# A change to a kernel

A Trainium2 kernel in raw Bass. Each change is traced through the code before it is run; then its result is given, and at the end why.

## The inputs

From the reference program:

~~~python
D_MODEL = 1024
BATCH = 1
SEQ = 512
DEPTH = 2
HEAD_DIM = 64
SWA_Q_HEADS = 8
SWA_KV_HEADS = 2
SWA_GROUP = SWA_Q_HEADS // SWA_KV_HEADS
SWA_WINDOW = 128
MOBA_HEADS = 8
MOBA_BLOCK = 256
MOBA_TOPK = 3
MOBA_Q_CHUNK = 128
HGRN_HEADS = 8
HGRN_DK = D_MODEL // HGRN_HEADS
HGRN_DV = D_MODEL // HGRN_HEADS
HGRN_WIDTH = HGRN_HEADS * HGRN_DK
HGRN_CHUNK = 64
D_FF = 2816
N_EVEN = (DEPTH + 1) // 2
N_ODD = DEPTH // 2
DEEPNORM_ALPHA = (2 * DEPTH) ** 0.25
DEEPNORM_BETA = (8 * DEPTH) ** -0.25
FFN_RES_WEIGHT = 0.5
LN_EPS = 1e-5
RMS_EPS = 1e-6
ATTN_SCALE = HEAD_DIM ** -0.5
SWA_Q_W = SWA_Q_HEADS * HEAD_DIM
SWA_KV_W = SWA_KV_HEADS * HEAD_DIM
MOBA_W = MOBA_HEADS * HEAD_DIM
EVEN_SPLITS = (SWA_Q_W, SWA_Q_W + SWA_KV_W, SWA_Q_W + 2 * SWA_KV_W,
               SWA_Q_W + 2 * SWA_KV_W + MOBA_W, SWA_Q_W + 2 * SWA_KV_W + 2 * MOBA_W)
EVEN_IN_WIDTH = SWA_Q_W + 2 * SWA_KV_W + 3 * MOBA_W
EVEN_OUT_WIDTH = SWA_Q_W + MOBA_W
_drawn_inputs = setup_inputs
def setup_inputs(seed: int = 0) -> dict:
    key = jax.random.key(seed)
    ks = jax.random.split(key, 13)
    f32 = jnp.float32
    def nrm(k, shape, scale):
        return jax.random.normal(k, shape, f32) * scale
    return {
        "x": nrm(ks[0], (BATCH, SEQ, D_MODEL), 1.0),
        "ffn_w1": nrm(ks[1], (DEPTH, 2, D_MODEL, D_FF), D_MODEL ** -0.5),
        "ffn_w3": nrm(ks[2], (DEPTH, 2, D_MODEL, D_FF), D_MODEL ** -0.5),
        "ffn_w2": nrm(ks[3], (DEPTH, 2, D_FF, D_MODEL), D_FF ** -0.5 * DEEPNORM_BETA),
        "ln_g": 1.0 + nrm(ks[4], (DEPTH, 3, D_MODEL), 0.02),
        "ln_b": nrm(ks[5], (DEPTH, 3, D_MODEL), 0.02),
        "attn_w_in": nrm(ks[6], (N_EVEN, D_MODEL, EVEN_IN_WIDTH), D_MODEL ** -0.5),
        "attn_sinks": nrm(ks[7], (N_EVEN, SWA_Q_HEADS), 1.0),
        "attn_w_out": nrm(ks[8], (N_EVEN, EVEN_OUT_WIDTH, D_MODEL), EVEN_OUT_WIDTH ** -0.5 * DEEPNORM_BETA),
        "hgrn_w_in": nrm(ks[9], (N_ODD, D_MODEL, 4 * HGRN_WIDTH), D_MODEL ** -0.5),
        "hgrn_norm_g": 1.0 + nrm(ks[10], (N_ODD, HGRN_DV), 0.02),
        "hgrn_w_out": nrm(ks[11], (N_ODD, HGRN_WIDTH, D_MODEL), HGRN_WIDTH ** -0.5 * DEEPNORM_BETA),
        "hgrn_lower_bounds": nrm(ks[12], (DEPTH, HGRN_WIDTH), 0.1),
    }
def setup_inputs(seed=0):
    import zlib
    import numpy as np
    out = dict(_drawn_inputs(seed))
    spreads = {}
    factors = {'attn_sinks': 8.0, 'hgrn_norm_g': 23.349, 'hgrn_lower_bounds': 8.0}
    for name, (base, spread) in spreads.items():
        noise = np.random.default_rng([zlib.crc32(name.encode()), seed]).standard_normal(out[name].shape)
        drawn = base * np.exp(spread * noise) if base else spread * noise
        out[name] = __import__('jax').numpy.asarray(drawn.astype(out[name].dtype))
    for name, factor in factors.items():
        out[name] = (out[name] * factor).astype(out[name].dtype)
    return out
~~~

## The kernel

This version passes the check below. Parts that the changes do not touch are left out, as marked.

~~~python
import numpy as np
import concourse.bass as bass
from concourse import mybir
from contextlib import ExitStack
F32 = mybir.dt.float32
F32R = mybir.dt.float32r
ALU = mybir.AluOpType
ACT = mybir.ActivationFunctionType
AX = mybir.AxisListType
P = 128
D = 1024
T = 512
DFF = 2816
NT = T // P
DC = D // P
GW = 256
NG = DFF // GW
SLAB = 2048
RING = 3
HALF = D // 2
# ... lines 21 to 27 left out
HALF_CHUNK = 64
FREE_AT_START = 4
HD = 64
# ... lines 31 to 36 left out
NP = 4
# ... lines 38 to 40 left out
PRODUCTS = ["P1", "P2", "P6", "P5", "P7", "P3", "P4"]
LEFT = {"P1": "A11", "P2": "A12", "P3": "S4", "P4": "A22", "P5": "S1", "P6": "S2", "P7": "S3"}
RIGHT = {"P1": "B11", "P2": "B21", "P3": "B22", "P4": "T4", "P5": "T1", "P6": "T2", "P7": "T3"}
LEFT_USER = {LEFT[name]: name for name in LEFT}
RIGHT_USER = {RIGHT[name]: name for name in RIGHT}
RIGHT_HALF = {RIGHT[name]: i % 2 for i, name in enumerate(PRODUCTS)}
# ... lines 47 to 80 left out
def mixer_schedule(kind):
# ... lines 82 to 84 left out
    steps = []
    if kind == "attn":
        steps += [("scores", 0)] + fill(1) + [("scores", 1)] + fill(1)
        for u in range(UNITS[4]):
            steps.append(("turn_probs", u))
            if u + 2 < UNITS[4]:
                steps.append(("scores", u + 2))
            steps += fill(FILLS[u][0])
            if u in TURN_OUT_AT:
                steps.append(("turn_out", TURN_OUT_AT[u]))
            steps += [("values", u)] + fill(FILLS[u][1])
        return steps + [("turn_out", 3)] + fill(2)
    for g in range(4):
        own = [("level", g, a) for a in range(0 if g == 0 else 2, 8)] + [("turn_keys", g), ("updates", g)]
        n = 4 * len(MIXER_SLABS[kind][1][g]) - 4
        for at, step in enumerate(own):
            steps += [step] + fill(n * (at + 1) // len(own) - n * at // len(own))
        steps.append(("outputs", g))
        if g < 3:
            steps.append(("level", g + 1, 0))
        steps += fill(1) + [("norm", g)] + fill(1)
        if g < 3:
            steps.append(("level", g + 1, 1))
        steps += fill(2) + [("turn_out", g)] if g < 3 else [("turn_out", g)] + fill(2)
    return steps
def splits(plan, urgent, reach):
    out = {}
    for at, step in enumerate(plan):
        if step[0] == "quarter" and step[2] == 3:
            near = [i for i in range(at + 1, min(at + 1 + reach, len(plan))) if plan[i][0] in urgent]
            out.setdefault(near[0] if near else at, []).append(step[1] + RING)
# ... lines 116 to 125 left out
def decay_at(m):
    return 2 * T - 4 * T // m
def build_trunk(nc, x_in, w1, w3, w2, ln_g, ln_b, aw_in, sinks, aw_out, hw_in, hnorm, hw_out, lbs_in, out,
# ... lines 129 to 133 left out
    slot_of, spare_slot, free = {}, {}, [0, 1, 2]
    for n, ph in enumerate(phases):
        s0 = bases[n][0]
        if ph[0] == "ffn":
            spare_slot[n] = free[2]
            for i in range(FFN_RING):
                slot_of[s0 + i] = free[i] if i < RING else free[1 - i % 2] if i < UPS else free[(i + 1 - UPS) % RING - 2]
        else:
            for i in range(SIZES[ph[0]][0]):
                slot_of[s0 + i] = free[i % RING]
            n_ = SIZES[ph[0]][0] % RING
            free = free[n_:] + free[:n_]
    before = [[p[0] for p in phases[:n] if p[0] != "ffn"] for n in range(len(phases))]
    block_base = [sum(mixer_blocks(kind) for kind in kinds) for kinds in before]
    out_base = [8 * len(kinds) for kinds in before]
    with ExitStack() as ctx:
        def sb(name, shape, dt=F32):
            return ctx.enter_context(nc.sbuf_tensor(name, shape, dt))
        def sem(name):
            return ctx.enter_context(nc.semaphore(name))
        raw = sb("raw", [P, RING, SLAB])
        w_hi = sb("w_hi", [P, RING, SLAB], F32R)
        w_lo = sb("w_lo", [P, RING, SLAB], F32R)
        x = sb("x", [P, NT, D])
        xt_hi = sb("xt_hi", [P, DC, T], F32R)
        xt_lo = sb("xt_lo", [P, DC, T], F32R)
# ... lines 160 to 167 left out
        gate = sb("gate", [P, 2, T])
        hid = sb("hid", [P, 2, T])
        h_hi = sb("h_hi", [P, 2, T], F32R)
        h_lo = sb("h_lo", [P, 2, T], F32R)
        psum = ctx.enter_context(nc.psum_tensor("psum", [P, 8 * T], F32))
        bank = [psum[:, i * T:(i + 1) * T] for i in range(8)]
        with ExitStack() as ffn_only:
# ... lines 175 to 178 left out
            hid_odd = over("hid_odd", [P, 2, T])
            left_sum1 = over("left_sum1", [P, 2, T // 2])
            a_hi = over("a_hi", [P, 5, 2, T // 2], F32R)
            a_lo = over("a_lo", [P, 5, 2, T // 2], F32R)
# ... lines 183 to 196 left out
        q_t = cut(2, 2, T)
        k_swa = cut(2, T)
        k_moba = cut(2, 2, T)
        v_swa = cut(NT, P)
        v_moba = cut(2, NT, GW)
        probs = cut(2, 8 * P)
        probs_t = cut(2, 8 * P)
        att_out_even = cut(NT, GW)
        dist_swa = cut(7 * P)
        dist_moba = [cut(3 * P), cut(3 * P), cut(4 * P)]
        att_out = [att_out_even, gate[:].rearrange("p j t -> p (j t)").rearrange("p (t n) -> p t n", n=GW)]
        cursor[0] = 0
        decay = cut(2, 2, T)
        qp = cut(2, 2, T)
        ks = cut(2, 2, T)
        values = cut(2, NT, GW)
        out_gate = cut(2, NT, GW)
        block_decay = cut(2 * T)
        squares = block_decay[:, 0:2 * T].rearrange("p (a b) -> p a b", b=P)
        within = cut(2, T)
        within_halves = within.rearrange("p h t -> p (h t)").rearrange("p (x i t) -> p x i t", i=2, t=HALF_CHUNK)
        keys_tok = cut(2, T)
        normed = keys_tok.rearrange("p h n -> p (h n)").rearrange("p (t n) -> p t n", n=GW)
        state = cut(2, 3, P)
        sig_pos, sig_neg = gate, hid
        def last_h(part, j):
            return part[:, 2 * j:2 * j + 2, T // 2:T]
        neg_max = sb("neg_max", [P, 3, 4])
        sums = sb("sums", [P, 4, 4])
# ... lines 226 to 248 left out
        ident_zeroed = sem("ident_zeroed")
        consts_ready = sem("consts_ready")
        raw_landed = [sem(f"raw_landed{i}") for i in range(RING)]
        hi_ready = sem("hi_ready")
        lo_ready = sem("lo_ready")
        up1_done = sem("up1_done")
        up3_done = sem("up3_done")
        gate_done = sem("gate_done")
        hid_done = sem("hid_done")
        h_hi_done = sem("h_hi_done")
        h_lo_done = sem("h_lo_done")
        y_done = sem("y_done")
        first_down_of_two = sem("first_down_of_two")
        even_landed = sem("even_landed")
        odd_landed = sem("odd_landed")
        left_summed = sem("left_summed")
        right_summed = sem("right_summed")
        left_hi_ready = sem("left_hi_ready")
        left_lo_ready = sem("left_lo_ready")
        right_hi_ready = sem("right_hi_ready")
        right_lo_ready = sem("right_lo_ready")
        product_done = sem("product_done")
        product_added = sem("product_added")
        kept_combined = sem("kept_combined")
        y_added = sem("y_added")
        par_loaded = [sem(f"par_loaded{i}") for i in range(2)]
        stat_done = sem("stat_done")
        var_ready = sem("var_ready")
        rstd_ready = sem("rstd_ready")
        centred = sem("centred")
        scaled = sem("scaled")
        ln_done = sem("ln_done")
        turn_done = sem("turn_done")
        xt_hi_done = sem("xt_hi_done")
        xt_lo_done = sem("xt_lo_done")
        out_stored = sem("out_stored")
        small_loaded = sem("small_loaded")
        lb_turned = sem("lb_turned")
        lb_exp = sem("lb_exp")
        set_up = sem("set_up")
        masks_step = sem("masks_step")
        proj_done = sem("proj_done")
        proj_kept = sem("proj_kept")
        kv_halves = sem("kv_halves")
        kv_copied = [sem(f"kv_copied{i}") for i in range(2)]
        scores_done = sem("scores_done")
# ... lines 295 to 318 left out
        def product_count(f, p, name, t=1):
            return 14 * (NP * f + p) + 2 * PRODUCTS.index(name) + t + 1
        def added_count(f, p, name, i):
            return N_ADDED * (NP * f + p) + ADDED[name] + i
        def left_count(f, p, name):
            return 7 * (NP * f + p) + LEFT_ORDER.index(name) + 1
        def right_count(f, p, name):
            return 7 * (NP * f + p) + RIGHT_ORDER.index(name) + 1
        def left_sum_count(f, p, name):
            return 4 * (NP * f + p) + LEFT_SUMS.index(name) + 1
        def right_sum_count(f, p, name):
            return 4 * (NP * f + p) + RIGHT_SUMS.index(name) + 1
        raw_free, w_free, raw_loads = {}, {}, {}
        last_raw, last_w, n_loads = {}, {}, [0] * RING
        for n, ph in enumerate(phases):
# ... lines 334 to 336 left out
            for i, name in enumerate(names):
                s, slot = s0 + i, slot_of[s0 + i]
                if name is None and i == UPS:
                    last_raw[slot] = right_lo_ready, right_count(f, NP - 1, "T2")
                    last_w[slot] = product_done, product_count(f, NP - 1, "P4")
                raw_free[s], w_free[s] = last_raw.get(slot), last_w.get(slot)
                n_loads[slot] += 1
                raw_loads[s] = 16 * n_loads[slot]
                last_raw[slot] = lo_ready, s + 1
                if name is None and (i < UPS or i == UPS + 1):
                    g = min(i // 2, NG - 1)
                    last_w[slot] = (up3_done if i % 2 or i > UPS else up1_done, 2 * (NG * f + g) + 2)
                elif name is None and i == UPS + 2:
                    last_w[slot] = first_down_of_two, f + 1
                    downs += 1
                elif name is None or name[0] == "down":
                    last_w[slot] = y_done, 8 * (downs + 1)
                    downs += name is not None
                else:
                    blocks += 2
                    last_w[slot] = proj_done, blocks
        def left_parts(name):
            k = LEFT_SLOT[name]
            if k < 2:
                return [part[:].rearrange("p j t -> p (j t)")[:, k * T:(k + 1) * T].rearrange("p (j t) -> p j t", j=2)
                        for part in (h_hi, h_lo)]
            return a_hi[:, k - 2], a_lo[:, k - 2]
        def left_source(name):
            first, second = slice(0, T // 2), slice(T // 2, T)
            return {"A11": hid[:, :, first], "A21": hid[:, :, second], "A12": hid_odd[:, :, first],
                    "A22": hid_odd[:, :, second], "S1": left_sum1[:], "S2": hid[:, :, first],
                    "S3": hid[:, :, second], "S4": hid_odd[:, :, first]}[name]
        def right_parts(n, name):
            cols = slice(RIGHT_HALF[name] * SLAB // 2, (RIGHT_HALF[name] + 1) * SLAB // 2)
            return [part[:, spare_slot[n], cols].rearrange("p (c n) -> p c n", c=2) for part in (w_hi, w_lo)]
# ... lines 372 to 377 left out
        def right_free(f, p, name):
            at = PRODUCTS.index(RIGHT_USER[name])
            if at >= 2:
                return product_done, product_count(f, p, PRODUCTS[at - 2])
            if p:
                return product_done, product_count(f, p - 1, ("P4", "P3")[at])
            return up1_done, 2 * (NG * f + 1) + 2
        LAST_BANKS = bank[4:8] + bank[0:4]
# ... lines 386 to 389 left out
        def _(sp):
            def load_slab(s, src):
                if raw_free[s]:
                    sp.wait_ge(*raw_free[s])
                dst = raw[:, slot_of[s], :]
                sp.dma_start(dst.rearrange("p (c n) -> p c n", n=src.shape[-1]), src).then_inc(raw_landed[slot_of[s]], 16)
            def load_even(n, f, p, src):
                if p:
                    sp.wait_ge(right_lo_ready, right_count(f, p - 1, "T2"))
                else:
                    sp.wait_ge(lo_ready, bases[n][0] + 3)
                sp.dma_start(raw[:, spare_slot[n], :].rearrange("p (c n) -> p c n", n=D), src).then_inc(even_landed, 16)
            def load_odd(n, f, p, src):
                if p:
                    sp.wait_ge(right_lo_ready, right_count(f, p - 1, "T4"))
# ... lines 405 to 413 left out
            def up_slab(w, g):
                return w[:, g * GW:(g + 1) * GW].rearrange("(c p) n -> p c n", p=P)
            def down_slab(w, g):
                return w[g * GW:(g + 1) * GW, :].rearrange("(c p) n -> p c n", p=P)
            def load_x(t):
                sp.dma_start(x[:, t, :], x_in[0, t * P:(t + 1) * P, :]).then_inc(x_loaded[t], 16)
            def load_x_half(t, half, landed):
                cols = slice(half * HALF, (half + 1) * HALF)
                sp.dma_start(x[:, t, cols], x_in[0, t * P:(t + 1) * P, cols]).then_inc(landed, 16)
            def load_first_half(half, src, landed):
                dst = raw[:, 0, half * SLAB // 2:(half + 1) * SLAB // 2]
                sp.dma_start(dst.rearrange("p (c n) -> p c n", n=GW),
                             src[:, half * DC // 2:(half + 1) * DC // 2, :]).then_inc(landed, 16)
# ... lines 427 to 432 left out
            for n, (kind, wi, _, _) in enumerate(phases):
                s0 = bases[n][0]
                if kind == "ffn":
# ... lines 436 to 457 left out
                    for p in range(NP):
# ... lines 459 to 487 left out
            for half in range(2):
                cols = slice(half * HALF, (half + 1) * HALF)
                sp.wait_ge(ln_done, NT * last_phase + NT + half)
                sp.dma_start(out[0, (NT - 1) * P:T, cols], x[:, NT - 1, cols]).then_inc(out_stored, 16)
            sp.wait_ge(out_stored, 16 * (NT + 1))
        @block.gpsimd
        def _(pool):
# ... lines 495 to 499 left out
            steps = [0]
            def then(op):
                op.then_inc(masks_step, 1)
                steps[0] += 1
                pool.wait_ge(masks_step, steps[0])
# ... lines 505 to 514 left out
            def attention_tables():
                for table, tiles in [(dist_swa, SWA_UNITS[0] + SWA_UNITS[1])] + list(zip(dist_moba, MOBA_UNITS)):
                    at = 0
# ... lines 518 to 527 left out
            def low(s):
                pool.wait_ge(hi_ready, s + 1)
                for part in range(4):
                    cols = slice(part * SLAB // 4, (part + 1) * SLAB // 4)
                    op = pool.tensor_tensor(w_lo[:, slot_of[s], cols], raw[:, slot_of[s], cols],
                                            w_hi[:, slot_of[s], cols].bitcast(F32), ALU.subtract)
                op.then_inc(lo_ready, 1)
# ... lines 535 to 544 left out
            pool.wait_ge(lo_ready, 2)
# ... lines 546 to 586 left out
        def _(act):
            def high(s):
                act.wait_ge(raw_landed[slot_of[s]], raw_loads[s])
                if w_free[s]:
                    act.wait_ge(*w_free[s])
                act.activation(w_hi[:, slot_of[s], :], raw[:, slot_of[s], :], ACT.Copy).then_inc(hi_ready, 1)
# ... lines 593 to 598 left out
            def gates(G):
                for j in range(2):
                    act.wait_ge(up1_done, 2 * G + j + 1)
                    if G:
                        act.wait_ge(hid_done, 2 * (G - 1) + j + 1)
                    act.activation(gate[:, j, :], bank[j][:], ACT.Silu).then_inc(gate_done, 1)
            def left_high(f, p, name):
                if p:
                    act.wait_ge(product_done, product_count(f, p - 1, LEFT_USER[name]))
                if name[0] == "S":
                    act.wait_ge(left_summed, left_sum_count(f, p, name))
                else:
                    act.wait_ge(hid_done, 2 * (NG * f + 2 * p + (name != "A11")) + 2)
                act.activation(left_parts(name)[0], left_source(name), ACT.Copy).then_inc(left_hi_ready, 1)
            def right_high(n, f, p, name):
# ... lines 614 to 616 left out
                else:
                    act.wait_ge(even_landed if name[1] == "1" else odd_landed, 16 * (NP * f + p + 1))
                act.activation(right_parts(n, name)[0], right_source(n, name), ACT.Copy).then_inc(right_hi_ready, 1)
            def hid_high(src, G, used, count):
                for j in range(2):
                    act.wait_ge(hid_done, 2 * G + j + 1)
# ... lines 623 to 638 left out
            act.activation(w_hi[:, 0, 0:SLAB // 2], raw[:, 0, 0:SLAB // 2], ACT.Copy).then_inc(hi_half_ready, 1)
            first_turn_high(1)
            act.wait_ge(raw_landed[0], 16)
            act.activation(w_hi[:, 0, SLAB // 2:SLAB], raw[:, 0, SLAB // 2:SLAB], ACT.Copy).then_inc(hi_ready, 1)
# ... lines 643 to 683 left out
            def exponentials(u):
                pair, tiles, _, _ = attention_unit(u)
                act.wait_ge(neg_max_ready, u + 1)
                at = 0
# ... lines 688 to 702 left out
            def turned_out_high(outs, K, last):
                for j in range(2):
                    act.wait_ge(out_turned, outs + j + 1)
# ... lines 706 to 711 left out
            for n, (kind, _, _, _) in enumerate(phases):
                s0, K0, H0 = bases[n]
                if kind == "ffn":
# ... lines 715 to 754 left out
                    for j in range(2):
                        act.wait_ge(hid_done, 2 * (G0 + NG))
# ... lines 757 to 761 left out
                else:
                    slabs, plan = mixer_slabs(kind), mixer_schedule(kind)
                    block, outs = block_base[n], out_base[n]
# ... lines 765 to 802 left out
        def _(dve):
            def turn_low(turn, t):
                for b in range(2):
                    dve.wait_ge(xt_hi_done, 8 * turn + 2 * t + b + 1)
                    part = (slice(None), slice(4 * b, 4 * b + 4), slice(t * P, (t + 1) * P))
                    dve.tensor_tensor(xt_lo[part], bank[4 + 2 * (t % 2) + b].rearrange("p (c n) -> p c n", n=P),
                                      xt_hi[part].bitcast(F32), ALU.subtract).then_inc(xt_lo_done, 1)
            def hiddens(G):
                dst = (hid, hid_odd)[G % NG % 2]
                for j in range(2):
                    dve.wait_ge(gate_done, 2 * G + j + 1)
                    dve.wait_ge(up3_done, 2 * G + j + 1)
                    dve.tensor_tensor(dst[:, j, :], bank[2 + j][:], gate[:, j, :], ALU.mult).then_inc(hid_done, 1)
# ... lines 816 to 820 left out
            def left_sum(f, p, name):
                a, b, op, sum_of = {"S1": ("A21", "A22", ALU.add, None), "S3": ("A11", "A21", ALU.subtract, None),
                                    "S2": ("S1", "A11", ALU.subtract, "S1"), "S4": ("A12", "S2", ALU.subtract, "S2")}[name]
                dve.wait_ge(hid_done, 2 * (NG * f + 2 * p + 1) + 2)
# ... lines 825 to 827 left out
            def left_low(f, p, name):
                dve.wait_ge(left_hi_ready, left_count(f, p, name))
                hi, lo = left_parts(name)
                dve.tensor_tensor(lo, left_source(name), hi.bitcast(F32), ALU.subtract).then_inc(left_lo_ready, 1)
            def right_sum(n, f, p, name):
                a, b, op, sum_of = {"T3": ("B22", "B12", ALU.subtract, None), "T2": ("T3", "B11", ALU.add, "T3"),
                                    "T1": ("B12", "B11", ALU.subtract, None), "T4": ("B21", "T2", ALU.subtract, "T2")}[name]
                dve.wait_ge(even_landed, 16 * (NP * f + p + 1))
                dve.wait_ge(odd_landed, 16 * (NP * f + p + 1))
# ... lines 837 to 839 left out
            def right_low(n, f, p, name):
                dve.wait_ge(right_hi_ready, right_count(f, p, name))
                hi, lo = right_parts(n, name)
                dve.tensor_tensor(lo, right_source(n, name), hi.bitcast(F32), ALU.subtract).then_inc(right_lo_ready, 1)
# ... lines 844 to 846 left out
            def add_product(f, p, name, b0, targets, weight):
                for t in range(2):
                    dve.wait_ge(product_done, product_count(f, p, name, t))
                    for i, (row, half) in enumerate(targets):
                        if (row, t, half) in added_at:
                            dve.wait_ge(product_added, added_at[row, t, half])
                        added_at[row, t, half] = added_count(f, p, name, t * len(targets) + i + 1)
                        dve.scalar_tensor_tensor(out=x_piece(row, t, half), in0=bank[b0 + t][:], scalar=weight / ALPHA,
                                                 in1=x_piece(row, t, half), op0=ALU.mult,
                                                 op1=ALU.add).then_inc(product_added, 1)
            def keep_product(f, p, name, b0, kept, weight):
                for t in range(2):
                    dve.wait_ge(product_done, product_count(f, p, name, t))
                    if p == 0:
                        op = dve.tensor_scalar(kept[:, t, :], bank[b0 + t][:], weight / ALPHA, None, ALU.mult)
                    else:
                        dve.wait_ge(product_added, added_count(f, p - 1, name, t + 1))
                        op = dve.scalar_tensor_tensor(out=kept[:, t, :], in0=bank[b0 + t][:], scalar=weight / ALPHA,
                                                      in1=kept[:, t, :], op0=ALU.mult, op1=ALU.add)
                    op.then_inc(product_added, 1)
            combined = [0]
            def combine_kept(f):
# ... lines 869 to 871 left out
                dve.wait_ge(product_added, added_count(f, NP - 1, "P6", 2))
# ... lines 873 to 877 left out
                for row, half in ((0, 1), (1, 0), (1, 1)):
                    for t in range(2):
                        dve.wait_ge(product_added, added_at[row, t, half])
# ... lines 881 to 929 left out
            def keep_heads(u):
# ... lines 931 to 941 left out
                for i in range(2):
                    cols = slice((of_group + i) * HD, (of_group + i + 1) * HD)
# ... lines 944 to 954 left out
            def level(g, a):
                q_, k_, par = qp[:, g % 2], ks[:, g % 2], g % 2
                dve.wait_ge(level_done, 8 * g + a + 1)
                if a == 0:
                    for i in range(2):
                        rows = slice(i * HALF_CHUNK, (i + 1) * HALF_CHUNK)
# ... lines 961 to 983 left out
                else:
                    n_ = HALF_CHUNK // (2 * m)
                    for i in range(2):
                        rows = slice(i * HALF_CHUNK, (i + 1) * HALF_CHUNK)
# ... lines 988 to 1025 left out
            def last_down_and_norm(n, K, weight):
# ... lines 1027 to 1053 left out
                def normalise_halves(t):
                    dve.wait_ge(rstd_ready, NT * n + t + 1)
                    for half in range(2):
                        cols = slice(half * HALF, (half + 1) * HALF)
                        dve.scalar_tensor_tensor(out=x[:, t, cols], in0=x[:, t, cols], scalar=rstd[:, t:t + 1],
                                                 in1=lnb[:, cols], op0=ALU.mult, op1=ALU.add).then_inc(ln_done, 1)
# ... lines 1060 to 1092 left out
            def first_low(s):
                dve.wait_ge(hi_ready, s + 1)
                dve.tensor_tensor(w_lo[:, s, :], raw[:, s, :], w_hi[:, s, :].bitcast(F32),
                                  ALU.subtract).then_inc(lo_ready, 1)
            def first_turn_low(b):
                for t in range(2):
                    dve.wait_ge(xt_hi_done, 2 * b + t + 1)
                    part = (slice(None), slice(4 * b, 4 * b + 4), slice(t * P, (t + 1) * P))
                    dve.tensor_tensor(xt_lo[part], bank[4 + 2 * t + b].rearrange("p (c n) -> p c n", n=P),
                                      xt_hi[part].bitcast(F32), ALU.subtract).then_inc(xt_lo_done, 1)
            def first_low_half(half, ready, done):
                dve.wait_ge(ready, 1)
                cols = slice(half * SLAB // 2, (half + 1) * SLAB // 2)
                dve.tensor_tensor(w_lo[:, 0, cols], raw[:, 0, cols], w_hi[:, 0, cols].bitcast(F32),
                                  ALU.subtract).then_inc(done, 1)
# ... lines 1108 to 1110 left out
            first_low_half(1, hi_ready, lo_ready)
# ... lines 1112 to 1132 left out
            for n, (kind, _, _, weight) in enumerate(phases):
                s0, K0, H0 = bases[n]
                if kind == "ffn":
                    G0 = NG * ffn_index[n]
# ... lines 1137 to 1140 left out
                    for p in range(NP):
# ... lines 1142 to 1146 left out
                        if p:
                            add_product(fi, p - 1, "P4", 4, [(1, 0)], weight)
# ... lines 1149 to 1154 left out
                        keep_product(fi, p, "P1", 4, kept1, weight)
                        add_product(fi, p, "P2", 6, [(0, 0)], weight)
# ... lines 1157 to 1159 left out
                        if p < NP - 1:
# ... lines 1161 to 1163 left out
                        keep_product(fi, p, "P6", 4, kept6, weight)
                        right_low(n, fi, p, "T3")
                        add_product(fi, p, "P5", 6, [(0, 1), (1, 1)], weight)
                        right_low(n, fi, p, "B22")
                        if p == NP - 1:
                            combine_kept(fi)
                        add_product(fi, p, "P7", 4, [(1, 0), (1, 1)], weight)
                        add_product(fi, p, "P3", 6, [(0, 1)], weight)
                        right_low(n, fi, p, "T4")
                        if p < NP - 1:
                            right_low(n, fi, p + 1, "B21")
                    hiddens(G0 + NG - 2)
                    add_product(fi, NP - 1, "P4", 4, [(1, 0)], weight)
                    dve.wait_ge(product_added, N_ADDED * NP * (fi + 1))
# ... lines 1178 to 1180 left out
                    hiddens(G0 + NG - 1)
                    for j in range(2):
                        dve.wait_ge(h_hi_done, 2 * (H0 + 2) + j + 1)
                        dve.tensor_tensor(last_h(xt_lo, j), hid[:, j, :].rearrange("p (c n) -> p c n", c=2),
                                          last_h(xt_hi, j).bitcast(F32), ALU.subtract).then_inc(h_lo_done, 1)
                    last_down_and_norm(n, K0 + 1, weight)
                else:
                    slabs, plan = mixer_slabs(kind), mixer_schedule(kind)
                    banks = bank[0:2] if kind == "attn" else bank[6:8]
                    outs = out_base[n]
                    if kind == "attn":
                        dve.wait_ge(masks_step, MASK_STEPS + TABLE_STEPS)
                    if kind == "hgrn":
                        dve.memset(within_halves[HALF_CHUNK:P, :, 0, :], 0.0)
                        decays_and_keys(0, 0, block_base[n])
                        decays_and_keys(0, 1, block_base[n])
                    for step in plan:
# ... lines 1198 to 1218 left out
                        elif step[0] == "turn_out":
                            for j in range(2):
                                dve.wait_ge(h_hi_done, 2 * (H0 + step[1]) + j + 1)
                                src, high_, low_ = bank[4 + j], h_hi[:, j, :], h_lo[:, j, :]
                                if step[1] == 3:
                                    src, high_, low_ = (src.rearrange("p (c n) -> p c n", c=2), last_h(xt_hi, j),
                                                        last_h(xt_lo, j))
# ... lines 1226 to 1228 left out
        def _(pe):
            def three(out_, w, xs, first, last):
                pe.matmul(out_, w[0], xs[0], start=first, stop=False)
                pe.matmul(out_, w[0], xs[1], start=False, stop=False)
                return pe.matmul(out_, w[1], xs[0], start=False, stop=last)
            def features(out_, slot, j, tok, first_slab=False):
                for c in range(DC):
                    if first_slab and c == DC // 2:
                        pe.wait_ge(lo_ready, 1)
                        pe.wait_ge(xt_lo_done, 4)
                    cols = slice(c * GW + j * P, c * GW + (j + 1) * P)
                    mm = three(out_, (w_hi[:, slot, cols], w_lo[:, slot, cols]),
                               (xt_hi[:, c, tok], xt_lo[:, c, tok]), c == 0, c == DC - 1)
                return mm
            def turn(turn_no, t):
                if t >= 2:
                    pe.wait_ge(xt_lo_done, 8 * turn_no + 2 * (t - 1))
                if turn_no:
                    pe.wait_ge(ln_done, NT * (turn_no - 1) + t + 1)
                else:
                    pe.wait_ge(x_loaded[t], 16)
                for b in range(2):
                    for c in range(4):
# ... lines 1252 to 1262 stand in the diff
                pe.wait_ge(left_lo_ready, left_count(f, p, LEFT[name]))
# ... lines 1264 to 1277 stand in the diff
                    pe.transpose(bank[1][:, 0:P], ident[:], ident[:])
            def begin(n, first_two):
                K = bases[n][1]
                if n == 0:
                    for b in range(2):
                        for t in range(2):
                            pe.wait_ge((x_half_loaded, x_loaded)[b][t], 16)
                            for c in range(4):
                                mm = pe.transpose(bank[4 + 2 * t + b][:, c * P:(c + 1) * P],
                                                  x[:, t, (4 * b + c) * P:(4 * b + c + 1) * P], ident[:])
                            mm.then_inc(turn_done, 1)
                        keep_clock((12, 8)[b])
                    pe.wait_ge(lo_half_ready, 1)
                    pe.wait_ge(xt_lo_done, 2)
                else:
                    if phases[n - 1][0] != "ffn":
                        turn(n, 0)
                        turn(n, 1)
                    pe.wait_ge(lo_ready, bases[n][0] + 1)
                    pe.wait_ge(y_added, FREE_AT_START + 8 * K - 2)
                    if phases[n - 1][0] != "ffn":
# ... lines 1299 to 1301 left out
                pe.wait_ge(lo_ready, bases[n][0] + 2)
# ... lines 1303 to 1317 left out
            def left_operand(c, t, last):
                if last:
                    in_half = slice(t % 2 * P, t % 2 * P + P)
                    return last_h(xt_hi, c)[:, t // 2, in_half], last_h(xt_lo, c)[:, t // 2, in_half]
                return h_hi[:, c, t * P:(t + 1) * P], h_lo[:, c, t * P:(t + 1) * P]
            def down_quarter(s, K, H, t, banks, last=False):
                slot = slot_of[s]
                if t == 0:
                    pe.wait_ge(lo_ready, s + 1)
                    pe.wait_ge(h_lo_done, 2 * H + 2)
                for k in (2 * t, 2 * t + 1):
# ... lines 1329 to 1331 left out
                    for c in range(2):
                        cols = slice(c * D + half * HALF, c * D + (half + 1) * HALF)
                        mm = three(banks[k % len(banks)][:], left_operand(c, t, last),
                                   (w_hi[:, slot, cols], w_lo[:, slot, cols]), c == 0, c == 1)
                    mm.then_inc(y_done, 1)
            def last_downs(n, s, K, H):
                def part(which, tiles):
                    slot = slot_of[s + which]
                    for t in tiles:
                        for half in range(2):
                            for c in range(2):
                                cols = slice(c * D + half * HALF, c * D + (half + 1) * HALF)
                                mm = three(LAST_BANKS[2 * t + half][:], left_operand(c, t, which == 1),
                                           (w_hi[:, slot, cols], w_lo[:, slot, cols]),
                                           which == 0 and c == 0, which == 1 and c == 1)
                            if which:
                                mm.then_inc(y_done, 1)
                    return mm
                pe.wait_ge(lo_ready, s + 1)
# ... lines 1351 to 1353 left out
                pe.wait_ge(lo_ready, s + 2)
# ... lines 1355 to 1363 left out
            def token_tiles(out_, slot, tiles, n_, first_col):
                for t in tiles:
                    at = t * n_ % T
                    tok = slice(t * P, (t + 1) * P)
                    for c in range(DC):
                        cols = slice(c * GW + first_col, c * GW + first_col + n_)
                        mm = three(out_[:, at:at + n_], (xt_hi[:, c, tok], xt_lo[:, c, tok]),
                                   (w_hi[:, slot, cols], w_lo[:, slot, cols]), c == 0, c == DC - 1)
                return mm
            def mixer_first_two(s0, slabs):
                def first_two(s, half, tiles):
                    for j in tiles:
                        out_ = bank[proj_bank(s, j)]
                        if slabs[s][0] == "kv" and j == 1:
                            mm = token_tiles(out_, slot_of[s0 + s], [2 * half, 2 * half + 1], P, P)
                        else:
                            tok = slice(half * T // 2, (half + 1) * T // 2)
                            mm = features(out_[:, tok], slot_of[s0 + s], j, tok)
                        if half:
                            mm.then_inc(proj_done, 1)
                return first_two
            def ffn_first_two(s0):
                def first_two(s, half, tiles):
                    tok = slice(half * T // 2, (half + 1) * T // 2)
                    for j in tiles:
                        mm = features(bank[2 * s + j][:, tok], slot_of[s0 + s], j, tok,
                                      s0 + s + half + j == 0)
                        if half:
                            mm.then_inc((up1_done, up3_done)[s], 1)
                return first_two
            def projected(s, name, quarter, block):
                slot = slot_of[s]
                j, half = divmod(quarter, 2)
                if quarter == 0:
                    pe.wait_ge(lo_ready, s + 1)
# ... lines 1399 to 1402 left out
                if not token_major:
                    for c in range(4 * half, 4 * half + 4):
                        cols = slice(c * GW + j * P, c * GW + (j + 1) * P)
                        mm = three(out_, (w_hi[:, slot, cols], w_lo[:, slot, cols]),
                                   (xt_hi[:, c, :], xt_lo[:, c, :]), c == 0, c == DC - 1)
                else:
                    mm = token_tiles(out_, slot, [2 * j + half], GW, 0)
                if half == 1:
                    mm.then_inc(proj_done, 1)
            def scores(u, blocks_needed):
# ... lines 1413 to 1420 left out
                at = 0
                for tile, keys in tiles:
                    for i in range(2):
                        rows = slice(i * HD, (i + 1) * HD)
                        kt = k_swa[rows, g, :] if pair < 4 else k_moba[rows, g % 2, pair % 2, :]
                        mm = pe.matmul(psum[:, (2 + i) * T + at:(2 + i) * T + at + len(keys) * P],
                                       q_t[rows, g % 2, pair % 2, tile * P:(tile + 1) * P],
                                       kt[:, keys[0] * P:(keys[-1] + 1) * P], start=True, stop=True)
                    at += len(keys) * P
                mm.then_inc(scores_done, 1)
            def turn_probs(u, H):
# ... lines 1432 to 1438 left out
                for b in range(blocks):
                    mm = pe.transpose(psum[:, 4 * T + b * P:4 * T + (b + 1) * P],
                                      probs[:, u % 2, b * P:(b + 1) * P], ident[:])
                mm.then_inc(probs_turned, 1)
            def weigh_values(u, blocks_needed):
# ... lines 1444 to 1450 left out
                for i in range(2):
                    head = 2 * pair + i
                    for tile, keys in tiles:
                        for key in keys:
                            v_ = v_swa[:, key, (head // 4) * HD:(head // 4 + 1) * HD] if head < 8 else \
                                v_moba[:, (head // 4) % 2, key, (head % 4) * HD:(head % 4 + 1) * HD]
                            mm = pe.matmul(bank[6 + i][:, tile * HD:(tile + 1) * HD],
# ... lines 1458 to 1460 left out
                if ends:
                    mm.then_inc(head_done, 1)
            def level_products(g, a, blocks_needed):
# ... lines 1464 to 1471 left out
                for x_ in range(8):
                    h, c = divmod(x_, 4)
                    for i in range(1 if m == HALF_CHUNK else 2):
                        keys = slice(c * P + i * HALF_CHUNK, c * P + (i + 1) * HALF_CHUNK)
                        if a == 0:
                            n_, rhs = HALF_CHUNK, qp[:, g % 2, h, keys]
                        elif m == HALF_CHUNK:
                            n_, rhs = HALF_CHUNK, qp[:, g % 2, h, c * P + m:(c + 1) * P]
                        else:
                            n_ = HALF_CHUNK // 2
                            rhs = qp[:, g % 2, h, keys].rearrange("p (b two e) -> p b two e", two=2, e=m)[:, :, 1, :]
                        out_ = bank[2 + a % 2][i * HALF_CHUNK:(i + 1) * HALF_CHUNK, x_ * n_:(x_ + 1) * n_]
                        mm = pe.matmul(out_, ks[:, g % 2, h, keys], rhs, start=True, stop=True)
                mm.then_inc(level_done, 1)
            def turn_keys(g, H):
# ... lines 1487 to 1489 left out
                for h in range(2):
                    for c in range(4):
                        mm = pe.transpose(bank[4 + h][:, c * P:(c + 1) * P], ks[:, g % 2, h, c * P:(c + 1) * P], ident[:])
                    mm.then_inc(keys_turned, 1)
            def updates(g, blocks_needed):
# ... lines 1495 to 1497 left out
                for h in range(2):
                    for c in range(3):
                        mm = pe.matmul(bank[2 + h][:, c * P:(c + 1) * P], keys_tok[:, h, c * P:(c + 1) * P],
                                       values[:, g % 2, c, h * P:(h + 1) * P], start=True, stop=True)
                mm.then_inc(updates_done, 1)
            def outputs(g):
                pe.wait_ge(states_ready, g + 1)
                for c in range(4):
                    for h in range(2):
                        out_ = bank[4 + c // 2][:, (c % 2) * GW + h * P:(c % 2) * GW + (h + 1) * P]
                        chunk = slice(c * P, (c + 1) * P)
                        mm = pe.matmul(out_, within[:, h, chunk], values[:, g % 2, c, h * P:(h + 1) * P],
                                       start=True, stop=c == 0)
                        if c:
                            mm = pe.matmul(out_, qp[:, g % 2, h, chunk], state[:, h, c - 1, :], start=False, stop=True)
                    if c % 2:
                        mm.then_inc(outputs_done, 1)
            def turn_out(src):
                for j in range(2):
                    for t in range(NT):
                        mm = pe.transpose(bank[4 + j][:, t * P:(t + 1) * P], src[:, t, j * P:(j + 1) * P], ident[:])
                    mm.then_inc(out_turned, 1)
            pe.wait_ge(consts_ready, 2)
            for n, (kind, _, _, _) in enumerate(phases):
                s0, K0, H0 = bases[n]
                if kind == "ffn":
                    G0 = NG * ffn_index[n]
                    begin(n, ffn_first_two(s0))
                    fi = ffn_index[n]
                    up(s0 + 2, G0 + 1, up1_done, gate_done, 0)
                    up(s0 + 3, G0 + 1, up3_done, hid_done, 2)
                    for p in range(NP):
                        G = G0 + 2 * p + 2
                        up(s0 + 4 * p + 4, G, up1_done, gate_done, 0)
                        product(n, fi, p, "P1", 4)
                        product(n, fi, p, "P2", 6)
                        up(s0 + 4 * p + 5, G, up3_done, hid_done, 2)
                        product(n, fi, p, "P6", 4)
                        product(n, fi, p, "P5", 6)
                        up(s0 + 4 * p + 6, G + 1, up1_done, gate_done, 0)
                        product(n, fi, p, "P7", 4)
                        product(n, fi, p, "P3", 6)
                        up(s0 + 4 * p + 7, G + 1, up3_done, hid_done, 2)
                        product(n, fi, p, "P4", 4)
                    G = G0 + NG - 1
                    up(s0 + UPS - 1, G, up1_done, gate_done, 0)
                    pe.wait_ge(product_added, N_ADDED * NP * (fi + 1))
                    down(s0 + UPS, K0, H0)
                    up(s0 + UPS + 1, G, up3_done, hid_done, 2)
                    last_downs(n, s0 + UPS + 2, K0 + 1, H0 + 2)
                else:
                    slabs, plan = mixer_slabs(kind), mixer_schedule(kind)
                    banks = bank[0:2] if kind == "attn" else bank[6:8]
                    first = block_base[n]
                    block = first + 4
                    turned = outs = 0
                    begin(n, mixer_first_two(s0, slabs))
                    for step in plan:
                        what, g = step[0], step[1]
                        if what == "quarter":
                            name, group = slabs[step[1]]
                            if name == "down":
                                if step[2] == 0 and kind == "attn":
                                    pe.wait_ge(proj_kept, block)
                                down_quarter(s0 + step[1], K0 + group, H0 + group, step[2], banks)
                            else:
                                if kind == "attn" and step[2] == 0:
                                    downs = sum(x[0] == "down" for x in slabs[:step[1]])
# ... lines 1566 to 1571 left out
                        elif what == "turn_probs":
                            turn_probs(step[1], H0 + outs)
# ... lines 1574 to 1587 left out
                        elif kind == "attn":
# ... lines 1589 to 1592 left out
                            outs += 1
# ... lines 1594 to 1596 left out
                    for t in range(NT):
                        down_quarter(s0 + len(slabs) - 1, K0 + 3, H0 + 3, t, LAST_BANKS, last=True)
_INS = ["x", "ffn_w1", "ffn_w3", "ffn_w2", "ln_g", "ln_b", "attn_w_in", "attn_sinks", "attn_w_out",
        "hgrn_w_in", "hgrn_norm_g", "hgrn_w_out", "hgrn_lower_bounds"]
def kernel(**inputs):
# ... lines 1602 to 1609 left out
    args.append(nc.dram_tensor("out_x", (1, T, D), F32, kind="ExternalOutput").ap())
    build_trunk(nc, *args)
    return run_bass_kernel_spmd(nc, [arrays], core_ids=[0]).results[0]["out_x"]
~~~

## The check

Each version is built for the chip and then run in the instruction-level simulator with its race detector on. The run must end, and the outputs must be finite and agree with the reference within bounds. A version can fail by a data race, a semaphore race, a deadlock, NaN or inf, wrong values, a read of memory that it has not written, or a refusal by the build. The simulator fills memory that was never written with NaN and refuses most reads of bytes that still belong to an earlier tile.

## Change 1, to the kernel above

~~~diff
--- before.py
+++ after.py
@@ -1252,11 +1252,29 @@
                         mm = pe.transpose(bank[4 + 2 * (t % 2) + b][:, c * P:(c + 1) * P],
                                           x[:, t, (4 * b + c) * P:(4 * b + c + 1) * P], ident[:])
                     mm.then_inc(turn_done, 1)
+            def crossed(outs, operands, steps):
+                last = [None, None]
+                for phase in range(2):
+                    for c in range(steps):
+                        for a, b in ((0, 0), (0, 1), (1, 0)):
+                            for o in range(2):
+                                half = o if phase == 0 else 1 - o
+                                rows = slice(half * HALF_CHUNK, (half + 1) * HALF_CHUNK)
+                                w, xs = operands(o, c)
+                                last[o] = pe.matmul(outs[o][:], w[a][rows], xs[b][rows],
+                                                    start=phase == 0 and c == 0 and a + b == 0,
+                                                    stop=phase == 1 and c == steps - 1 and a == 1)
+                return last
             def up(s, G, done, freed, b0):
                 pe.wait_ge(lo_ready, s + 1)
                 for j in range(2):
                     pe.wait_ge(freed, 2 * G - 1 + j)
-                    features(bank[b0 + j], slot_of[s], j, slice(0, T)).then_inc(done, 1)
+                slot = slot_of[s]
+                def operands(j, c):
+                    cols = slice(c * GW + j * P, c * GW + (j + 1) * P)
+                    return (w_hi[:, slot, cols], w_lo[:, slot, cols]), (xt_hi[:, c, :], xt_lo[:, c, :])
+                for mm in crossed((bank[b0], bank[b0 + 1]), operands, DC):
+                    mm.then_inc(done, 1)
             def product(n, f, p, name, b0):
                 a_hi_, a_lo_ = left_parts(LEFT[name])
                 b_hi_, b_lo_ = right_parts(n, RIGHT[name])
@@ -1264,14 +1282,13 @@
                 pe.wait_ge(right_lo_ready, right_count(f, p, RIGHT[name]))
                 at = PRODUCTS.index(name)
                 q, last_user = (p, PRODUCTS[at - 2]) if at >= 2 else (p - 1, ("P4", "P3")[at])
-                for t in range(2):
+                if q >= 0:
+                    n_targets = (2, 1)[last_user not in ("P5", "P7")]
+                    pe.wait_ge(product_added, added_count(f, q, last_user, 2 * n_targets))
+                def operands(t, c):
                     tok = slice(t * P, (t + 1) * P)
-                    if q >= 0:
-                        n_targets = (2, 1)[last_user not in ("P5", "P7")]
-                        pe.wait_ge(product_added, added_count(f, q, last_user, n_targets * (t + 1)))
-                    for c in range(2):
-                        mm = three(bank[b0 + t][:], (a_hi_[:, c, tok], a_lo_[:, c, tok]),
-                                   (b_hi_[:, c, :], b_lo_[:, c, :]), c == 0, c == 1)
+                    return (a_hi_[:, c, tok], a_lo_[:, c, tok]), (b_hi_[:, c, :], b_lo_[:, c, :])
+                for mm in crossed((bank[b0], bank[b0 + 1]), operands, 2):
                     mm.then_inc(product_done, 1)
             def keep_clock(times):
                 for _ in range(times):
~~~

### Trace

1. The hunks in order.
 - New helper `crossed(outs, operands, steps)`: two output banks, contraction cut into partition halves 0-63 and 64-127, two phases, both banks interleaved.
 - `up`: both `freed` waits come before any matmul. Banks `b0`, `b0+1` are filled by `crossed` with `steps = DC = 8`. `done` is incremented on the last matmul of each bank.
 - `product`: the per-`t` `product_added` wait becomes one wait for the higher count. Banks `b0`, `b0+1` are filled with `steps = 2`. `product_done` is incremented on the last matmul of each bank.

2. Shapes. In `up`, `w_hi[:, slot, cols]` is [128, 128] and `xt_hi[:, c, :]` is [128, 512]. `[rows]` gives 64 partitions starting at 0 or 64, so K=64, M=128, N=512 into one 2 KiB bank. In `product`, `a_hi_[:, c, tok]` is [128, 128] and `b_hi_[:, c, :]` is [128, 512]. Both operands of every matmul start at the same partition, 0 or 64, which are legal row positions. F32R pairs with F32R. The closure binds `slot`, `a_hi_` and the others within the same call. The operands are legal.

3. Is the arithmetic still the same sum? Each output gets the (a,b) pairs (0,0), (0,1), (1,0), for each `c`, in phases 0 and 1. Output 0 uses half 0 then half 1; output 1 uses half 1 then half 0. Every product over 128 rows is therefore formed once. `start` is true only for phase 0, c=0, a+b=0: once per bank, on that bank's first matmul. `stop` is true once, at phase 1, c=steps-1, (1,0). The outputs are different banks, so neither start clears the other's bits. Only the order of additions changes.

4. Could the moved waits deadlock? In `up` with G=1, `freed` must reach 1 and then 2, meaning both halves of group 0. For `up1_done` these come from `gates(0)`, fed by group 0's earlier `up1_done`; for `up3_done` they come from `hiddens(0)`, fed by gates and `up3_done` of group 0. A middle trip, G=6, wants 11 and 12, again from group 5. The last, G=10, wants 19 and 20 from group 9. None needs a matmul behind the wait. The `j=1` wait formerly stood after the first increment for `j=0`, but `gates(G-1)` for both `j` precedes `gates(G)` on ScalarE and `hiddens(G-1)` for both `j` precedes `hiddens(G)` on VectorE, so nothing needed that increment first.

5. The same for `product`. For P1 at p=0, q=-1: no wait. For P6 at p=0, the last user is P1, `n_targets` is 1, and the wait is for `added_count(f, 0, "P1", 2)`, equal to the old count at t=1. For P3 at p=1, the last user is P5, `n_targets` is 2, and the wait is for index 4, again the old t=1 value. The adds behind it wait on the last user's `product_done` only, issued earlier on this queue. The remaining VectorE steps are partly left out, but the old code needed that same count before its own second half. No cycle appears.

6. Do the increments cover all writes to the bank? `last[0]` is the next-to-last matmul and `last[1]` the last. The Trainium skill's TensorE page states that matmuls complete in program order, packed tiles included, so a consumer of bank `b0` released by `last[0]` follows all earlier writes to it. `up1_done` and `product_done` advance by two per call, as before. The counts hold.

7. Do two row tiles ever meet in one bank? Within phase 0 of `up`, output 0 always uses rows 0-63 into `bank[b0]`, output 1 rows 64-127 into `bank[b0+1]`. The pairs run concurrently on different row tiles but in different banks, so this interior closes.

8. The phase boundary, for `up` with b0=0. The last two matmuls of phase 0 (c=7, a=1, b=0) are A0: rows 0-63 into bank 0, and A1: rows 64-127 into bank 1. The first two of phase 1 (c=0, a=b=0) are B0: rows 64-127 into bank 0, and B1: rows 0-63 into bank 1. A0 and B0 write bank 0 from different row tiles, all four quadrants (M=128). A1 and B1 do the same in bank 1. Between them stands no wait, only queue position.

9. Is queue position enough? The Trainium skill's PSUM page says different row tiles may not access one bank at the same time, that the ISA does not restrict it, and that software must synchronise; such writes were measured to raise the collision error or give wrong sums. In favour of the change, B0 shares rows 64-127 with A1 and must follow it there, while A0 started before A1 and ends before it. In time, A0's stream of 512 columns would be about over when B0 begins. For B1 after A1, though, rows 0-63 come free when A0 ends; only monotone starts behind B0 hold B1 back. Nothing but timing and monotone issue separates the pairs: no semaphore orders them.

10. How the passing code treats this: `scores` uses rows `i*HD` with bank `2 + i`, so each row tile keeps its own bank inside a unit. It never writes one bank from two row tiles without an engine's semaphore between. The new boundary occurs in every `up` via `crossed`, and in every `product` (boundary after c=1) in banks 4/5 or 6/7.

11. Neighbouring calls: `product` P1 fills banks 4 and 5, then P2 fills 6 and 7, so the end of one and the start of the next differ in bank. Refills of banks 0-7 wait on `gate_done`, `hid_done` or `product_added`, which follow the previous matmuls. Those places close, leaving the phase boundary.

12. Forecast: operands, counts, flags and waits hold. The one open access is the exchange of banks between row tiles at `phase == 1`, met first in the first `up` of the first FFN and repeated on every schedule. With the race detector on, two unsynchronised writes from different row tiles into one bank are likely reported as a bank conflict. The in-order argument through the shared row tile leaves a real chance of a pass.

Verdict before the run: it fails with a data race (chance of passing: 39 in 100).

### Result

The version failed with a data race.

~~~text
PsumBankConflict: PSUM bank conflict (core 0): PE WRITE(psum) and the earlier PE WRITE(psum) both use PSUM bank 0, partitions 0-31, and nothing orders them: the earlier instruction is PE instruction #292 and engine PE is only synchronized with PE instructions through #197. PSUM collision: two Tensor Engine matmuls from different row tiles (stationary operands at SBUF partitions 0 and 64, tiling mode 64x128) write the same PSUM bank quadrant (partitions 0-127 and 0-127) without ordering. The PE array runs different row tiles of one tiling mode concurrently; on trn2 this is NRT error 1004 (PSUM_COLLISION) at 4 or more fp32 columns per matmul and silently wrong sums at 1-2 columns.
Prior Instruction I-6680 :  PE Matmult out=[dt.float32@psum_set:[[4096, 128], [1, 512]]] in=[dt.float32r@xt_hi_set+3584:[[4096, 64], [1, 512]], dt.float32r@w_lo_set+5888:[[6144, 64], [1, 128]]] start_tensor_calc=False stop_tensor_calc=False tile_size=(64, 128) tile_position=(0, 0) 
Current Instruction I-6682 :  PE Matmult out=[dt.float32@psum_set:[[4096, 128], [1, 512]]] in=[dt.float32r@xt_hi_set+262144:[[4096, 64], [1, 512]], dt.float32r@w_hi_set+397312:[[6144, 64], [1, 128]]] start_tensor_calc=False stop_tensor_calc=False tile_size=(64, 128) tile_position=(64, 0) 
~~~

## Trying a fix

Step 8 already located it. The prior I-6680 (`w_lo_set+5888`: slot 2, c=7, j=0, rows 0-63) is A0; the current I-6682 (`w_hi_set+397312`: row 64, slot 2, c=0) is B0. Both write bank 0. A repair must make phase 1 wait for both phase-0 endings; placing it in `crossed` covers every caller.

~~~diff
--- before.py
+++ after.py
@@ -269,4 +269,5 @@
         right_lo_ready = sem("right_lo_ready")
         product_done = sem("product_done")
+        half_crossed = sem("half_crossed")
         product_added = sem("product_added")
         kept_combined = sem("kept_combined")
@@ -1253,7 +1254,13 @@
                                           x[:, t, (4 * b + c) * P:(4 * b + c + 1) * P], ident[:])
                     mm.then_inc(turn_done, 1)
+            half_crossings = [0]
             def crossed(outs, operands, steps):
                 last = [None, None]
                 for phase in range(2):
+                    if phase == 1:
+                        for mm in last:
+                            mm.then_inc(half_crossed, 1)
+                        half_crossings[0] += 2
+                        pe.wait_ge(half_crossed, half_crossings[0])
                     for c in range(steps):
                         for a, b in ((0, 0), (0, 1), (1, 0)):
~~~

The wait counts completion of the last phase-0 matmul of each output, so both banks are quiet before their row tiles change. Increments of the next call follow this wait on the queue, and the cumulative target rises by two per call, so neither a semaphore race nor a deadlock should arise. Row tiles remain paired inside each phase. The remaining risks are one extra semaphore and a later fault at another bank hand-over, where the existing consumer waits should already give order. Chance of passing: 87 in 100.

The patched version passed the check.

The run confirms that a wait between the phases in `crossed` clears the conflict, and that the moved waits and split sums hold in the simulator; the patched version was not run on a chip. The patch cures the fault for every `up` and `product`. It gives up the overlap of phase 0's tail with phase 1's start and keeps the interleaved row tiles.

## Why change 1 failed

The deciding rule is printed in the message and in the Trainium skill's PSUM page: different row tiles may not write one bank quadrant together, and software must synchronise them. In-order starts and ends still allow overlap. Before the change, `three` was given all 128 partitions in `up` and `product`, so these banks had no row tiles to change between.

A chip would likely be harmed: the skill page measured error 1004 at 4 or more columns, and here there are 512 (this kernel not run there).

The trace in hindsight. The forecast was right. Step 8 decided it by naming the pair in the message; step 9 brought the rule.

Two side claims are false. Step 5: "The adds behind it wait on the last user's `product_done` only". The printed `add_product` and, for p above 0, `keep_product` also wait on `product_added`; those counts come from earlier adds on VectorE, so no cycle follows. Step 11: "Refills of banks 0-7 wait on `gate_done`, `hid_done` or `product_added`". P1 and P2 at p=0 have q=-1, so `if q >= 0` adds no such wait, as step 5 had said for P1. What orders those refills rests partly on left-out lines; the patched run reported no conflict there.

Step 4's "The last, G=10" holds for the first FFN only: `G0 = NG * ffn_index[n]` raises G in the later ones. The same argument holds there.

Step 10's "without an engine's semaphore between" rested partly on left-out waits in `scores`. The first result settles step 9's doubt: the shared row tile of the intervening matmul does not order the pair for the checker. It shows nothing about deadlock. The patched version keeps the moved waits and ran to its end, which bears out steps 3, 4 and 6 in the simulator.

To carry over. When matmuls of one tiling mode from different row tiles write the same quadrant of one PSUM bank, in the same columns or in others, check that a semaphore wait or an explicit drain orders the later one after the earlier one's completion, directly or through a consumer that waited for it. TensorE queue order does not suffice there.
